# A change to a kernel

A Trainium2 kernel in raw Bass. Each change is traced through the code before it is run; then its result is given, and at the end why.

## The inputs

From the reference program:

~~~python
D_MODEL = 1024
BATCH = 1
SEQ = 1024
DEPTH = 1
N_HEADS = 8
HEAD_DIM = 64
ATTN_WIDTH = N_HEADS * HEAD_DIM
CONV_CH = D_MODEL - ATTN_WIDTH
IN_COLS = 2 * CONV_CH + 3 * ATTN_WIDTH
CONV_WIDTH = 31
ROT_DIM = HEAD_DIM // 4
ROPE_THETA = 500000.0
DILATED_PATTERNS = ((128, 1), (512, 4), (2048, 16))
N_EXPERTS = 32
TOP_K = 4
D_FF = D_MODEL
SWIGLU_LIMIT = 7.0
SWIGLU_ALPHA = 1.702
MOE_BLOCK = 128
NORM_EPS = 1e-6
kernel_name = "hybrid_conv_dilated_attn_moe_adaln"
F32 = jnp.float32
_drawn_inputs = setup_inputs
def setup_inputs(seed: int = 0) -> dict:
    key = jax.random.key(seed)
    ks = jax.random.split(key, 24)
    def nrm(k, shape, scale):
        return jax.random.normal(k, shape, F32) * scale
    x = nrm(ks[0], (BATCH, SEQ, D_MODEL), 1.0)
    c = nrm(ks[1], (BATCH, D_MODEL), 1.0)
    positions = (jax.random.randint(ks[2], (BATCH, 1), 0, 4096, dtype=jnp.int32)
                 + jnp.arange(SEQ, dtype=jnp.int32)[None, :])
    return {
        "x": x,
        "c": c,
        "positions": positions,
        "w_ada": nrm(ks[3], (DEPTH, D_MODEL, 6 * D_MODEL), 0.5 * D_MODEL ** -0.5),
        "b_ada": nrm(ks[4], (DEPTH, 6 * D_MODEL), 0.02),
        "g_mix": 1.0 + nrm(ks[5], (DEPTH, D_MODEL), 0.05),
        "w_in": nrm(ks[6], (DEPTH, D_MODEL, IN_COLS), D_MODEL ** -0.5),
        "conv_w": nrm(ks[7], (DEPTH, CONV_WIDTH, 1, CONV_CH), CONV_WIDTH ** -0.5),
        "conv_b": nrm(ks[8], (DEPTH, CONV_CH), 0.02),
        "conv_ln_g": 1.0 + nrm(ks[9], (DEPTH, CONV_CH), 0.05),
        "conv_ln_b": nrm(ks[10], (DEPTH, CONV_CH), 0.02),
        "w_out": nrm(ks[11], (DEPTH, D_MODEL, D_MODEL), D_MODEL ** -0.5),
        "g_ffn": 1.0 + nrm(ks[12], (DEPTH, D_MODEL), 0.05),
        "w_router": nrm(ks[13], (DEPTH, D_MODEL, N_EXPERTS), D_MODEL ** -0.5),
        "b_router": nrm(ks[14], (DEPTH, N_EXPERTS), 0.01),
        "w_gu": nrm(ks[15], (DEPTH, N_EXPERTS, D_MODEL, 2 * D_FF), D_MODEL ** -0.5),
        "b_gu": nrm(ks[16], (DEPTH, N_EXPERTS, 2 * D_FF), 0.02),
        "w_down": nrm(ks[17], (DEPTH, N_EXPERTS, D_FF, D_MODEL), D_FF ** -0.5),
        "b_down": nrm(ks[18], (DEPTH, N_EXPERTS, D_MODEL), 0.02),
        "g_final": 1.0 + nrm(ks[19], (D_MODEL,), 0.05),
    }
def setup_inputs(seed=0):
    import zlib
    import numpy as np
    out = dict(_drawn_inputs(seed))
    spreads = {}
    factors = {'g_mix': 3.934,
     'conv_b': 6.215,
     'conv_ln_g': 4.508,
     'conv_ln_b': 21.65,
     'b_router': 13.891,
     'b_gu': 8.0,
     'b_down': 24.442,
     'g_ffn': 2.859}
    for name, (base, spread) in spreads.items():
        noise = np.random.default_rng([zlib.crc32(name.encode()), seed]).standard_normal(out[name].shape)
        drawn = base * np.exp(spread * noise) if base else spread * noise
        out[name] = __import__('jax').numpy.asarray(drawn.astype(out[name].dtype))
    for name, factor in factors.items():
        out[name] = (out[name] * factor).astype(out[name].dtype)
    return out
~~~

## The kernel

This version passes the check below. Parts that the changes do not touch are left out, as marked.

~~~python
import math
from contextlib import ExitStack
import numpy as np
import concourse.bass as bass
from concourse import mybir
F32 = mybir.dt.float32
BF16 = mybir.dt.bfloat16
I32 = mybir.dt.int32
U32 = mybir.dt.uint32
ALU = mybir.AluOpType
ACT = mybir.ActivationFunctionType
AX_X = mybir.AxisListType.X
P = 128
T = 1024
TT = T // P
D = 1024
KD = D // P
HALF = 512
CH = 512
CT = CH // P
TAPS = 31
PADDED = T + TAPS - 1
HEADS = 8
HD = 64
ROT = 16
THETA = 500000.0
QT = HEADS * HD // P
NE = 32
TOPK = 4
LIMIT = 7.0
ALPHA = 1.702
EPS = 1e-6
PIECE = 256
SLOTS = 256
WIDTHS = tuple(range(64, SLOTS + 1, 32))
CLASSES = len(WIDTHS)
MORE = 16
VISITS = NE + MORE
NEVER = 8192.0
RING = 12
RING1 = 8
BIG = 1e30
FT = D // P
LINKS_PER_VISIT = 7
ROUND = 12582912.0
TWO_PI_A = 6.28125
TWO_PI_B = float(np.float32(round((2 * math.pi - 6.28125) * 2**20) / 2**20))
TWO_PI_C = float(2 * math.pi - TWO_PI_A - TWO_PI_B)
class Chain:
    def __init__(self, engine, sem):
        self.engine, self.sem, self.count, self.base = engine, sem, 0, 0
    def loop(self, turn, per):
        self.start, self.per = self.count, per
        self.base = turn * per
    def end(self, times):
        assert self.count - self.start == self.per, (self.count - self.start, self.per)
        self.base = (times - 1) * self.per
    def mark(self, ins):
        self.count += 1
        ins.then_inc(self.sem, 1)
    def wait(self):
        self.engine.wait_ge(self.sem, self.base + self.count)
    def __call__(self, ins):
        self.mark(ins)
        self.wait()
def decoder_layer(nc, x, c, positions, w_ada, b_ada, g_mix, w_in, conv_w, conv_b, conv_ln_g, conv_ln_b,
                  w_out, g_ffn, w_router, b_router, w_gu, b_gu, w_down, b_down, g_final, out):
    ctx = ExitStack()
    with ctx:
        def sb(name, shape, dt=F32):
            return ctx.enter_context(nc.sbuf_tensor(name, shape, dt))
        def sem(name):
            return ctx.enter_context(nc.semaphore(name))
        xn_rows = nc.dram_tensor("xn_rows", (T, D), F32).ap()
        sum_rows = nc.dram_tensor("sum_rows", (T + SLOTS, D), F32).ap()
        ring = sb("ring", [P, RING, KD, PIECE])
        high = ring[:, RING1:RING].rearrange("p s k n -> p (s k n)")
        qT = high[:, 0:QT * T].rearrange("p (f t) -> p f t", f=QT)
        kT = high[:, QT * T:2 * QT * T].rearrange("p (f t) -> p f t", f=QT)
        at_h = 0
        at_u = at_h + KD * T
        at_y = at_u + CT * PADDED
        at_v = at_y + CT * T
        at_trig = at_v + TT * HALF
        at_mask = at_trig + 2 * T
        arena = sb("arena", [P, at_mask + T])
        def part(start, size, **dims):
            view = arena[:, start:start + size]
            if dims:
                (name, n), = dims.items()
                view = view.rearrange(f"p ({name} n) -> p {name} n", **{name: n})
            return view
# ... lines 93 to 113 left out
        h2T = [part(at_v + i * D, D, k=KD) for i in range(2)]
        acc_sb = [part(at_v + 2 * D + i * D, D) for i in range(2)]
        square = part(at_trig, D)
        b_down_sb = arena[0:NE, at_trig + D:at_trig + 2 * D]
        gate2_b = part(at_u + 2 * D, D)
        g_cols = part(at_u + 3 * D, TT * NE * 4).bitcast(BF16).rearrange("p (t e n) -> p t e n", t=TT, e=NE)
        gates = part(at_mask, TT * NE, t=TT)
        place = part(at_mask + TT * NE, TT * NE, t=TT)
        g_rest = part(at_mask + 2 * TT * NE, TT * NE, t=TT)
        is_before = part(at_y, MORE * NE, o=MORE)
        more_before = part(at_y + MORE * NE, MORE * NE, o=MORE)
        xT = part(at_v, KD * SLOTS, k=KD)
        got = [part(at_v + 2 * D + b * D, D) for b in range(2)]
        actT = part(at_y, FT * SLOTS, k=FT)
        yT = part(at_y + FT * SLOTS, KD * SLOTS, k=KD)
        y_nat = [part(at_h + b * D, D) for b in range(2)]
        onehot = part(at_h + 2 * D, TT * SLOTS // 2).bitcast(BF16).rearrange("p (t n) -> p t n", t=TT)
        g_buf, u_buf, s_buf, t_buf = (part(at_h + 3 * D + i * 2 * SLOTS, 2 * SLOTS, k=2) for i in range(4))
        fin = part(at_u, 4 * D, t=4)
        fin_square = part(at_y, D)
        g_fin_b = part(at_v, D)
# ... lines 135 to 140 left out
        C_ADA, C_MIX, C_FFN, C_CB, C_LG, C_LB = 8, 56, 64, 72, 76, 80
        conv_cols = sb("conv_cols", [P, TAPS * CT])
        bgu = sb("bgu", [P, NE, 2 * FT])
# ... lines 144 to 182 left out
        bias_e = sb("bias_e", [P, 2 * FT])
# ... lines 184 to 186 left out
        look = sb("look", [P, 2, 2])
        here = sb("here", [P, 2, 2])
# ... lines 189 to 195 left out
        v_int = sb("v_int", [P, 2, VISITS + 1], I32)
        o_tmp = sb("o_tmp", [P, 4, MORE])
        n_vis = sb("n_vis", [P, 1], I32)
        bank = [ctx.enter_context(nc.psum_tensor(f"bank{i}", [P, HALF], F32)) for i in range(4)]
        wide = [ctx.enter_context(nc.psum_tensor(f"wide{i}", [P, 2 * HALF], F32)) for i in range(2)]
        def half(i):
            return bank[i][:, :] if i < 4 else wide[(i - 4) // 2][:, (i % 2) * HALF:(i % 2 + 1) * HALF]
        list_ps = half(7)[:, 0:16].rearrange("p (b n) -> p b n", b=2)
        names = """small_loaded consts_made idents_made iotas_made chain_pool chain_dve
# ... lines 205 to 209 left out
            gate2_loaded b_down_loaded mixed mix_read x1_made ssq2_made rstd2_made xn_made xn_turned h2_low h2_high
            logits_summed top_made exp4_made picked_made gatesT_made bd_summed bd_read acc_made
            placed counted settles tables_ready zeros_made
            list_made list_summed gather_ready gathered_a gathered_b x2_turned x2_made
            pair_summed g_made pair_read t_made s_made act_made y_summed y_copied y_turned y_made
            scattered_a scattered_b g_final_loaded fin_ssq fin_rstd fin_made""".split()
        S = {n: sem(n) for n in names}
        dense_loaded = [sem(f"dense_loaded{i}") for i in range(RING1)]
        x_loaded = [sem(f"x_loaded{t}") for t in range(TT)]
        x_back = [sem(f"x_back{b}") for b in range(2)]
        xn_stored = [sem(f"xn_stored{b}") for b in range(2)]
        acc_stored = [sem(f"acc_stored{b}") for b in range(2)]
        fin_loaded = [sem(f"fin_loaded{b}") for b in range(4)]
        fin_stored = [sem(f"fin_stored{b}") for b in range(4)]
        piece_loaded = [sem(f"piece_loaded{i}") for i in range(RING)]
        def columns(w, first):
            return w[:, first:first + PIECE].rearrange("(k p) n -> p k n", p=P)
        def rows(v, n=P):
            return v.rearrange("(q p) -> q p", p=n)
        dense = [(columns(w_ada, i * PIECE), "mod_summed", i + 1) for i in range(8)]
        AG = len(dense)
        dense += [(columns(w_in, first), "ag_summed", used)
                  for first, used in ((0, 7), (CH, 8), (PIECE, 15), (CH + PIECE, 16))]
        QK = len(dense)
# ... lines 234 to 237 left out
        dense += [(columns(w_ada, (20 + i) * PIECE), "gates_summed", 5 + i) for i in range(4)]
        OUT = len(dense)
        dense += [(columns(w_out, i * PIECE), "mixed", TT) for i in range(4)]
        def dense_piece(n):
            return ring[:, n % RING1]
        def ring_slot(i):
            return (i + 6) % RING
        block = ctx.enter_context(nc.Block())
        @block.sync
        def _(sp):
            for t in range(TT):
                sp.dma_start(x_in[:, t, :], x[t * P:(t + 1) * P, :]).then_inc(x_loaded[t], 16)
            for n, (src, _, _) in enumerate(dense):
                if n >= RING1:
                    sp.wait_ge(S[dense[n - RING1][1]], dense[n - RING1][2])
                sp.dma_start(dense_piece(n), src).then_inc(dense_loaded[n % RING1], 16)
            def expert_piece(e, i):
                w, first = (w_gu, (i // 2) * PIECE + (i % 2) * D) if i < 8 else (w_down, (i - 8) * PIECE)
                return w[bass.ds(e, 1), :, first:first + PIECE].rearrange("a (k p) n -> p (a k) n", p=P)
            for i in range(RING):
                slot = ring_slot(i)
                if slot < RING1:
                    last = max(n for n in range(len(dense)) if n % RING1 == slot)
                    sp.wait_ge(S[dense[last][1]], dense[last][2])
                else:
                    sp.wait_ge(S["scored"], TT * HEADS)
                sp.dma_start(ring[:, slot], expert_piece(0, i)).then_inc(piece_loaded[i], 16)
            sp.wait_ge(S["tables_ready"], 1)
            with sp.Fori(1, VISITS) as v:
                cls = sp.value_load(v_int[0:1, 1, bass.ds(v, 1)], min_val=0, max_val=CLASSES)
                with sp.If(cls > 0):
                    e = sp.value_load(v_int[0:1, 0, bass.ds(v, 1)], min_val=0, max_val=NE - 1)
                    for i in range(RING):
                        if i < 8:
                            sp.wait_ge(S["pair_summed"], v * FT + (2 * (i // 2 + 1) - FT))
                        else:
                            sp.wait_ge(S["y_summed"], v * KD + (2 * (i - 7) - KD))
                        sp.dma_start(ring[:, ring_slot(i)], expert_piece(e, i)).then_inc(piece_loaded[i], 16)
            for t in range(TT):
                sp.wait_ge(S["fin_made"], t + 1)
                sp.dma_start(out[t * P:(t + 1) * P, :], fin[:, t % 4, :]).then_inc(fin_stored[t % 4], 16)
            for b in range(4):
                sp.wait_ge(fin_stored[b], 16 * TT // 4)
        @block.gpsimd
        def _(pool):
            link = Chain(pool, S["chain_pool"])
            G = nc.gpsimd
            def diagonal(m, view, value, base, pattern):
                link(G.affine_select(out=view, in_=view, compare_op=ALU.not_equal, fill=value, base=base, pattern=pattern,
                                     channel_multiplier=1))
# ... lines 288 to 313 left out
            def rsqrt_mean(t, sums, mean, result, ready, done):
                pool.wait_ge(S[ready], t + 1)
                link(G.tensor_scalar(mean[:, t:t + 1], sums[:, t:t + 1], 1.0 / D, EPS, ALU.mult, ALU.add))
                G.tensor_tensor(result[:, t:t + 1], mean[:, t:t + 1], minus_half[:, :], ALU.pow).then_inc(S[done], 1)
            for t in range(TT):
                rsqrt_mean(t, ssq, mean_sq, rstd, "ssq_made", "rstd_made")
            def reload(t):
                pool.dma_start(x_again[:, t % 2, :], x[t * P:(t + 1) * P, :]).then_inc(x_back[t % 2], 16)
# ... lines 322 to 354 left out
            def settle(before=None):
                if before is not None:
                    pool.wait_ge(S["settles"], before)
                G.tensor_tensor(settled[:, :], minus_half[0:1, :], minus_half[0:1, :], ALU.add).then_inc(S["settles"], 1)
            def gather(n, before=None):
                pool.wait_ge(S["gather_ready"], n + 1)
                settle(before)
                for b, done in enumerate(("gathered_a", "gathered_b")):
                    pool.indirect_dma_start(got[b], None, xn_rows, bass.IndirectOffsetOnAxis(ap=gather_i[:, b:b + 1], axis=0),
                                            bounds_check=T - 1, oob_is_err=False).then_inc(S[done], 16)
            def scatter(n):
                for b, done in enumerate(("scattered_a", "scattered_b")):
                    pool.wait_ge(S["y_made"], n * 4 + (2 * b + 2))
                    settle(n * 3 + (b + 1))
                    pool.indirect_dma_start(sum_rows, bass.IndirectOffsetOnAxis(ap=scatter_i[:, b:b + 1], axis=0), y_nat[b], None,
                                            bounds_check=T + SLOTS - 1, oob_is_err=True, compute_op=ALU.add).then_inc(S[done], 16)
            gather(0)
            with pool.Fori(0, VISITS) as v:
                cls = pool.value_load(v_int[0:1, 1, bass.ds(v, 1)], min_val=0, max_val=CLASSES)
                with pool.If(cls > 0):
                    scatter(v)
                    gather(v + 1, v * 3 + 3)
            n = pool.value_load(n_vis[0:1, 0:1], min_val=NE, max_val=VISITS)
            scatter(n)
            pool.wait_ge(S["scattered_a"], n * 16 + 32)
            settle(n * 3 + 3)
            pool.wait_ge(S["scattered_b"], n * 16 + 32)
# ... lines 382 to 391 left out
        def _(act):
            A = nc.scalar
# ... lines 394 to 453 left out
            def copy_attn(qt):
                act.wait_ge(S["attn_turned"], qt + 1)
                A.copy(attnT[:, :, qt * P:(qt + 1) * P], half(3).rearrange("p (f t) -> p f t", f=QT)).then_inc(S["attn_made"], 1)
            ITEMS = TT * HEADS
# ... lines 458 to 484 left out
            def turn_x(n):
                for k in range(KD):
                    if k % 2 == 0:
                        act.wait_ge(S["x2_turned"], n * 4 + (k // 2 + 1))
                    ins = A.activation(xT[:, k, :], wide[0][:, (k % 4) * SLOTS:(k % 4 + 1) * SLOTS], ACT.Identity,
                                       scale=scale2[:, k:k + 1], bias=mod2[:, k:k + 1])
                    if k % 2:
                        ins.then_inc(S["x2_made"], 1)
            act.wait_ge(S["tables_ready"], 1)
            for m in range(2):
                A.copy(yT[:, m, 0:1], yT[:, m, 1:2]).then_inc(S["y_copied"], 1)
            turn_x(0)
            with act.Fori(0, VISITS) as v:
                cls = act.value_load(v_int[0:1, 1, bass.ds(v, 1)], min_val=0, max_val=CLASSES)
                with act.If(cls > 0):
                    for j in range(FT):
                        act.wait_ge(S["g_made"], v * FT + (j + 1))
                        A.activation(s_buf[:, j % 2, :], g_buf[:, j % 2, :], ACT.Sigmoid, scale=ALPHA).then_inc(S["s_made"], 1)
                    turn_x(v + 1)
                    for m in range(KD):
                        act.wait_ge(S["y_summed"], v * KD + (m + 1))
                        A.copy(yT[:, m, :], half(6 + m % 2)[:, 0:SLOTS]).then_inc(S["y_copied"], 1)
            for t in range(TT):
                act.wait_ge(fin_loaded[t % 4], 16 * (t // 4 + 1))
                if t >= 1:
# ... lines 510 to 512 left out
        def _(dve):
            link = Chain(dve, S["chain_dve"])
            V = nc.vector
# ... lines 516 to 640 left out
            ITEMS = TT * HEADS
# ... lines 642 to 759 left out
            link(V.tensor_copy(g_cols[:, :, :, 5], g_rest))
            for b in range(2):
                dve.wait_ge(acc_stored[b], 16 * TT // 2)
            for buf in (got[0], got[1], part(at_y, 4 * D)):
                V.memset(buf, 0.0)
            V.tensor_copy(here[:, 0, :], slot_id[:, :])
            link(V.memset(wide[1][:, :], 0.0))
            for ps in bank:
                V.memset(ps[:, :], 0.0).then_inc(S["pair_read"], 1)
            dve.wait_ge(S["pair_read"], 4)
            V.memset(o_tmp[:, 3, :], 0.0).then_inc(S["tables_ready"], 1)
            def write_list(n):
                e = dve.value_load(v_int[0:1, 0, bass.ds(n, 1)], min_val=0, max_val=NE - 1)
                V.tensor_copy(g_e[:, :, :], g_cols[:, :, bass.ds(e, 1), :].rearrange("p t a n -> p t (a n)"))
                link(V.tensor_scalar(place_e[:, :], place[:, :, bass.ds(e, 1)].rearrange("p t a -> p (t a)"),
                                     v_tab[:, 2, bass.ds(n, 1)], None, ALU.subtract))
                for t in range(TT):
                    ins = V.tensor_scalar(onehot[:, t, :], iota_b[:, :], place_e[:, t:t + 1], None, ALU.is_equal)
                ins.then_inc(S["list_made"], 1)
            def read_list(n):
                dve.wait_ge(S["list_summed"], n + 1)
                link(V.tensor_copy(list_sb[:, :, :], list_ps))
                V.tensor_tensor(look[:, 0, :], list_sb[:, :, 0], list_sb[:, :, 1], ALU.add)
                V.tensor_tensor(list_sb[:, :, 6], slot_id[:, :], list_sb[:, :, 2], ALU.mult)
                link(V.tensor_tensor(look[:, 1, :], list_sb[:, :, 3], list_sb[:, :, 4], ALU.add))
                V.tensor_tensor(list_sb[:, :, 7], slot_id[:, :], list_sb[:, :, 6], ALU.subtract)
                link(V.tensor_tensor(look[:, 1, :], look[:, 1, :], list_sb[:, :, 5], ALU.add))
                link(V.tensor_tensor(look[:, 0, :], look[:, 0, :], list_sb[:, :, 7], ALU.add))
                V.tensor_copy(gather_i[:, :], look[:, 0, :]).then_inc(S["gather_ready"], 1)
            def shift_lists(v):
                dve.wait_ge(S["scattered_a"], v * 16 + 16)
                dve.wait_ge(S["scattered_b"], v * 16 + 16)
                V.tensor_copy(scatter_i[:, :], here[:, 0, :])
                link(V.tensor_copy(gone_g[:, :], here[:, 1, :]))
            def y_out(n):
                for i in range(4):
                    b, h = i // 2, i % 2
                    dve.wait_ge(S["y_turned"], n * 4 + (i + 1))
                    hs = slice(h * HALF, (h + 1) * HALF)
                    V.scalar_tensor_tensor(out=y_nat[b][:, hs], in0=half(4 + h), scalar=gone_g[:, b:b + 1], in1=gate2_b[:, hs],
                                           op0=ALU.mult, op1=ALU.mult).then_inc(S["y_made"], 1)
            def finish_pair(v, j):
                dve.wait_ge(S["s_made"], v * FT + (j + 1))
                dve.wait_ge(S["t_made"], v * FT + (j + 1))
                V.tensor_tensor(actT[:, j, :], t_buf[:, j % 2, :], s_buf[:, j % 2, :], ALU.mult).then_inc(S["act_made"], 1)
            write_list(0)
            read_list(0)
            with dve.Fori(0, VISITS) as v:
                cls = dve.value_load(v_int[0:1, 1, bass.ds(v, 1)], min_val=0, max_val=CLASSES)
                with dve.If(cls > 0):
                    link.loop(v, LINKS_PER_VISIT)
                    e = dve.value_load(v_int[0:1, 0, bass.ds(v, 1)], min_val=0, max_val=NE - 1)
                    shift_lists(v)
                    V.tensor_copy(here[:, :, :], look[:, :, :])
                    link(V.tensor_copy(bias_e[:, :], bgu[:, bass.ds(e, 1), :].rearrange("p a j -> p (a j)")))
                    write_list(v + 1)
                    for j in range(FT):
                        if j == 2:
                            y_out(v)
                        if j == 4:
                            read_list(v + 1)
                        ps = bank[j % 4]
                        dve.wait_ge(S["pair_summed"], v * FT + (j + 1))
                        V.tensor_scalar(g_buf[:, j % 2, :], ps[:, 0:SLOTS], bias_e[:, j:j + 1], LIMIT, ALU.add,
                                        ALU.min).then_inc(S["g_made"], 1)
                        V.tensor_scalar(u_buf[:, j % 2, :], ps[:, SLOTS:2 * SLOTS], bias_e[:, FT + j:FT + j + 1], LIMIT + 1,
                                        ALU.add, ALU.min).then_inc(S["pair_read"], 1)
                        if j >= 1:
                            finish_pair(v, j - 1)
                        dve.wait_ge(S["pair_read"], v * FT + (j + 5))
                        V.scalar_tensor_tensor(out=t_buf[:, j % 2, :], in0=u_buf[:, j % 2, :], scalar=1.0 - LIMIT, in1=g_buf[:, j % 2, :],
                                               op0=ALU.max, op1=ALU.mult).then_inc(S["t_made"], 1)
                    finish_pair(v, FT - 1)
            n = dve.value_load(n_vis[0:1, 0:1], min_val=NE, max_val=VISITS)
            link.end(n)
            shift_lists(n)
# ... lines 836 to 842 left out
        def _(pe):
            M = nc.tensor
            def piece(n):
                pe.wait_ge(dense_loaded[n % RING1], 16 * (n // RING1 + 1))
                return dense_piece(n)
            def product(ps, pairs):
                pairs = list(pairs)
                for i, (w, m) in enumerate(pairs):
                    ins = M.matmul(ps, w, m, start=i == 0, stop=i == len(pairs) - 1)
                return ins
# ... lines 853 to 867 left out
            def mod_rows(first):
                for i in range(4):
                    w = piece(first + i)
                    product(wide[0][:, i * PIECE:(i + 1) * PIECE], ((c_bc[:, k, :], w[:, k, :]) for k in range(KD))).then_inc(S["gates_summed"], 1)
# ... lines 872 to 930 left out
            ITEMS = TT * HEADS
# ... lines 932 to 1019 left out
            def make_list(n):
                pe.wait_ge(S["list_made"], n + 1)
                for b in range(2):
                    ins = product(list_ps[:, b, :], ((onehot[:, t, b * P:(b + 1) * P], g_e[:, t, :]) for t in range(TT)))
                ins.then_inc(S["list_summed"], 1)
            def turn_x(n, first):
                pe.wait_ge(S["gathered_a"], n * 16 + 16)
                pe.wait_ge(S["gathered_b"], n * 16 + 16)
                for q in range(4):
                    if q >= 2:
                        pe.wait_ge(S["x2_made"], n * 4 + (q - 1))
                    elif not first:
                        pe.wait_ge(S["y_made"], n * 4 + (q - 1))
                    for k in (2 * q, 2 * q + 1):
                        for b in range(2):
                            at = (k % 4) * SLOTS + b * P
                            ins = M.transpose(wide[0][:, at:at + P], got[b][:, k * P:(k + 1) * P], ident[:, :])
                    ins.then_inc(S["x2_turned"], 1)
            def turn_y(n):
                pe.wait_ge(S["y_copied"], n * KD + 2)
                pe.wait_ge(S["x2_made"], n * 4 + 4)
                for i in range(4):
                    b, h = i // 2, i % 2
                    if i >= 2:
                        pe.wait_ge(S["y_made"], n * 4 + (i - 1))
                    for m in range(4):
                        ins = M.transpose(half(4 + h)[:, m * P:(m + 1) * P], yT[:, 4 * h + m, b * P:(b + 1) * P], ident[:, :])
                    ins.then_inc(S["y_turned"], 1)
            def visit(v, n):
                for j in range(FT):
                    if j == 0:
                        pe.wait_ge(S["x2_made"], v * 4 + 4)
                    if j == 2:
                        turn_y(v)
                    if j == 4:
                        make_list(v + 1)
                    if j % 2 == 0:
                        pe.wait_ge(piece_loaded[j], v * 16 + 16)
                        pe.wait_ge(piece_loaded[j + 1], v * 16 + 16)
                    pe.wait_ge(S["pair_read"], v * FT + (j + 1))
                    for half_p in range(2):
                        w = ring[:, ring_slot(2 * (j // 2) + half_p)]
                        ins = product(bank[j % 4][:, half_p * SLOTS:half_p * SLOTS + n],
                                      ((w[:, k, (j % 2) * P:(j % 2 + 1) * P], xT[:, k, 0:n]) for k in range(KD)))
                    ins.then_inc(S["pair_summed"], 1)
                turn_x(v + 1, False)
                pe.wait_ge(S["act_made"], v * FT + FT)
                for m in range(KD):
                    if m % 2 == 0:
                        pe.wait_ge(piece_loaded[8 + m // 2], v * 16 + 16)
                    pe.wait_ge(S["y_copied"], v * KD + (m + 1))
                    if m == 1:
                        pe.wait_ge(S["gather_ready"], v + 2)
                    w = ring[:, ring_slot(8 + m // 2)]
                    product(half(6 + m % 2)[:, 0:n],
                            ((w[:, k, (m % 2) * P:(m % 2 + 1) * P], actT[:, k, 0:n]) for k in range(FT))).then_inc(S["y_summed"], 1)
            pe.wait_ge(S["tables_ready"], 1)
            make_list(0)
            turn_x(0, True)
# ... lines 1079 to 1085 left out
_IN = ("x", "c", "positions", "w_ada", "b_ada", "g_mix", "w_in", "conv_w", "conv_b", "conv_ln_g", "conv_ln_b", "w_out", "g_ffn",
       "w_router", "b_router", "w_gu", "b_gu", "w_down", "b_down", "g_final")
_SHAPES = {"x": (T, D), "w_ada": (D, 6 * D), "w_in": (D, 2 * CH + 3 * HEADS * HD), "w_out": (D, D), "w_router": (D, NE),
           "w_gu": (NE, D, 2 * D), "w_down": (NE, D, D), "b_down": (NE, D)}
def kernel(**inputs):
# ... lines 1091 to 1094 left out
    for name in _IN:
# ... lines 1096 to 1098 left out
        views.append(nc.dram_tensor(f"in_{name}", a.shape, mybir.dt.from_np(a.dtype), kind="ExternalInput").ap())
    out = nc.dram_tensor("out", (T, D), F32, kind="ExternalOutput").ap()
# ... lines 1101 to 1104 left out
~~~

## The check

Each version is built for the chip and then run in the instruction-level simulator with its race detector on. The run must end, and the outputs must be finite and agree with the reference within bounds. A version can fail by a data race, a semaphore race, a deadlock, NaN or inf, wrong values, a read of memory that it has not written, or a refusal by the build. The simulator fills memory that was never written with NaN and refuses most reads of bytes that still belong to an earlier tile.

## Change 1, to the kernel above

~~~diff
--- before.py
+++ after.py
@@ -4,6 +4,7 @@
 import concourse.bass as bass
 from concourse import mybir
 F32 = mybir.dt.float32
+F32R = mybir.dt.float32r
 BF16 = mybir.dt.bfloat16
 I32 = mybir.dt.int32
 U32 = mybir.dt.uint32
@@ -37,10 +38,15 @@
 MORE = 16
 VISITS = NE + MORE
 NEVER = 8192.0
-RING = 12
-RING1 = 8
+PIECES = 12
+RING = 8
+RAW = 4
+UNIT = 128
+UNITS = PIECES * PIECE // UNIT
+PAIRS = 8
 BIG = 1e30
 FT = D // P
+FEW = 128
 LINKS_PER_VISIT = 7
 ROUND = 12582912.0
 TWO_PI_A = 6.28125
@@ -52,6 +58,8 @@
     def loop(self, turn, per):
         self.start, self.per = self.count, per
         self.base = turn * per
+    def again(self):
+        self.count = self.start
     def end(self, times):
         assert self.count - self.start == self.per, (self.count - self.start, self.per)
         self.base = (times - 1) * self.per
@@ -73,19 +81,27 @@
             return ctx.enter_context(nc.semaphore(name))
         xn_rows = nc.dram_tensor("xn_rows", (T, D), F32).ap()
         sum_rows = nc.dram_tensor("sum_rows", (T + SLOTS, D), F32).ap()
-        ring = sb("ring", [P, RING, KD, PIECE])
-        high = ring[:, RING1:RING].rearrange("p s k n -> p (s k n)")
-        qT = high[:, 0:QT * T].rearrange("p (f t) -> p f t", f=QT)
-        kT = high[:, QT * T:2 * QT * T].rearrange("p (f t) -> p f t", f=QT)
+        with ExitStack() as dense_only:
+            ring = dense_only.enter_context(nc.sbuf_tensor("ring", [P, RING, KD, PIECE], F32))
+            qk = dense_only.enter_context(nc.sbuf_tensor("qk", [P, 2, QT, T], F32))
+            first_part = dense_only.enter_context(nc.sbuf_tensor("first_part", [P, KD * T], F32))
+        qT, kT = qk[:, 0], qk[:, 1]
+        raw = sb("raw", [P, RAW, KD, PIECE])
+        w_hi = sb("w_hi", [P, PAIRS, KD, UNIT], F32R)
+        w_lo = sb("w_lo", [P, PAIRS, KD, UNIT], F32R)
+        x_hi = sb("x_hi", [P, KD, SLOTS], F32R)
+        x_lo = sb("x_lo", [P, KD, SLOTS], F32R)
+        act_hi = sb("act_hi", [P, FT, SLOTS], F32R)
+        act_lo = sb("act_lo", [P, FT, SLOTS], F32R)
         at_h = 0
         at_u = at_h + KD * T
         at_y = at_u + CT * PADDED
         at_v = at_y + CT * T
         at_trig = at_v + TT * HALF
         at_mask = at_trig + 2 * T
-        arena = sb("arena", [P, at_mask + T])
+        arena = sb("arena", [P, at_mask + T - at_u])
         def part(start, size, **dims):
-            view = arena[:, start:start + size]
+            view = first_part[:, start:start + size] if start < at_u else arena[:, start - at_u:start - at_u + size]
             if dims:
                 (name, n), = dims.items()
                 view = view.rearrange(f"p ({name} n) -> p {name} n", **{name: n})
@@ -114,7 +130,7 @@
         h2T = [part(at_v + i * D, D, k=KD) for i in range(2)]
         acc_sb = [part(at_v + 2 * D + i * D, D) for i in range(2)]
         square = part(at_trig, D)
-        b_down_sb = arena[0:NE, at_trig + D:at_trig + 2 * D]
+        b_down_sb = arena[0:NE, at_trig + D - at_u:at_trig + 2 * D - at_u]
         gate2_b = part(at_u + 2 * D, D)
         g_cols = part(at_u + 3 * D, TT * NE * 4).bitcast(BF16).rearrange("p (t e n) -> p t e n", t=TT, e=NE)
         gates = part(at_mask, TT * NE, t=TT)
@@ -122,13 +138,12 @@
         g_rest = part(at_mask + 2 * TT * NE, TT * NE, t=TT)
         is_before = part(at_y, MORE * NE, o=MORE)
         more_before = part(at_y + MORE * NE, MORE * NE, o=MORE)
-        xT = part(at_v, KD * SLOTS, k=KD)
+        xT = part(at_u, KD * SLOTS, k=KD)
+        y_nat = [part(at_v + b * D, D) for b in range(2)]
         got = [part(at_v + 2 * D + b * D, D) for b in range(2)]
-        actT = part(at_y, FT * SLOTS, k=FT)
-        yT = part(at_y + FT * SLOTS, KD * SLOTS, k=KD)
-        y_nat = [part(at_h + b * D, D) for b in range(2)]
-        onehot = part(at_h + 2 * D, TT * SLOTS // 2).bitcast(BF16).rearrange("p (t n) -> p t n", t=TT)
-        g_buf, u_buf, s_buf, t_buf = (part(at_h + 3 * D + i * 2 * SLOTS, 2 * SLOTS, k=2) for i in range(4))
+        yT = part(at_y, KD * SLOTS, k=KD)
+        g_buf, u_buf, s_buf, t_buf = (part(at_y + KD * SLOTS + i * 2 * SLOTS, 2 * SLOTS, k=2) for i in range(4))
+        onehot = part(at_trig, TT * SLOTS // 2).bitcast(BF16).rearrange("p (t n) -> p t n", t=TT)
         fin = part(at_u, 4 * D, t=4)
         fin_square = part(at_y, D)
         g_fin_b = part(at_v, D)
@@ -210,18 +225,18 @@
             gate2_loaded b_down_loaded mixed mix_read x1_made ssq2_made rstd2_made xn_made xn_turned h2_low h2_high
             logits_summed top_made exp4_made picked_made gatesT_made bd_summed bd_read acc_made
             placed counted settles tables_ready zeros_made
-            list_made list_summed gather_ready gathered_a gathered_b x2_turned x2_made
-            pair_summed g_made pair_read t_made s_made act_made y_summed y_copied y_turned y_made
+            list_made list_summed gather_ready gathered_a gathered_b x2_turned x2_made x_hi_made x_lo_made
+            w_hi_made w_lo_dve w_lo_pool pair_summed g_made pair_read t_made s_made p_made act_made y_summed y_copied y_turned y_made
             scattered_a scattered_b g_final_loaded fin_ssq fin_rstd fin_made""".split()
         S = {n: sem(n) for n in names}
-        dense_loaded = [sem(f"dense_loaded{i}") for i in range(RING1)]
+        dense_loaded = [sem(f"dense_loaded{i}") for i in range(RING)]
         x_loaded = [sem(f"x_loaded{t}") for t in range(TT)]
         x_back = [sem(f"x_back{b}") for b in range(2)]
         xn_stored = [sem(f"xn_stored{b}") for b in range(2)]
         acc_stored = [sem(f"acc_stored{b}") for b in range(2)]
         fin_loaded = [sem(f"fin_loaded{b}") for b in range(4)]
         fin_stored = [sem(f"fin_stored{b}") for b in range(4)]
-        piece_loaded = [sem(f"piece_loaded{i}") for i in range(RING)]
+        raw_loaded = [sem(f"raw_loaded{i}") for i in range(RAW)]
         def columns(w, first):
             return w[:, first:first + PIECE].rearrange("(k p) n -> p k n", p=P)
         def rows(v, n=P):
@@ -238,41 +253,55 @@
         dense += [(columns(w_ada, (20 + i) * PIECE), "gates_summed", 5 + i) for i in range(4)]
         OUT = len(dense)
         dense += [(columns(w_out, i * PIECE), "mixed", TT) for i in range(4)]
-        def dense_piece(n):
-            return ring[:, n % RING1]
-        def ring_slot(i):
-            return (i + 6) % RING
+        def dense_slot(n):
+            return (n + 2) % RING
+        def piece_of(u):
+            return (2 * (u // 4) + u % 2, (u // 2) % 2) if u < 2 * FT else (8 + (u - 2 * FT) // 2, u % 2)
+        def on_pool(u):
+            return u % 4 == 3
+        def made_dve(u):
+            return u + 1 - (u + 1) // 4
+        def made_pool(u):
+            return (u + 1) // 4
+        def unit_raw(u):
+            i, h = piece_of(u)
+            return raw[:, i % RAW, :, h * UNIT:(h + 1) * UNIT]
+        DVE_UNITS, POOL_UNITS = made_dve(UNITS - 1), made_pool(UNITS - 1)
+        few_classes = WIDTHS.index(FEW) + 1
         block = ctx.enter_context(nc.Block())
         @block.sync
         def _(sp):
             for t in range(TT):
                 sp.dma_start(x_in[:, t, :], x[t * P:(t + 1) * P, :]).then_inc(x_loaded[t], 16)
             for n, (src, _, _) in enumerate(dense):
-                if n >= RING1:
-                    sp.wait_ge(S[dense[n - RING1][1]], dense[n - RING1][2])
-                sp.dma_start(dense_piece(n), src).then_inc(dense_loaded[n % RING1], 16)
+                if n >= RING:
+                    sp.wait_ge(S[dense[n - RING][1]], dense[n - RING][2])
+                sp.dma_start(ring[:, dense_slot(n)], src).then_inc(dense_loaded[n % RING], 16)
             def expert_piece(e, i):
                 w, first = (w_gu, (i // 2) * PIECE + (i % 2) * D) if i < 8 else (w_down, (i - 8) * PIECE)
                 return w[bass.ds(e, 1), :, first:first + PIECE].rearrange("a (k p) n -> p (a k) n", p=P)
-            for i in range(RING):
-                slot = ring_slot(i)
-                if slot < RING1:
-                    last = max(n for n in range(len(dense)) if n % RING1 == slot)
-                    sp.wait_ge(S[dense[last][1]], dense[last][2])
+            for i in range(RAW):
+                last = max(n for n in range(len(dense)) if dense_slot(n) == i)
+                sp.wait_ge(S[dense[last][1]], dense[last][2])
+                sp.dma_start(raw[:, i], expert_piece(0, i)).then_inc(raw_loaded[i], 16)
+            def load(v, e, i):
+                old = (i - RAW) % PIECES
+                last = max(u for u in range(UNITS) if piece_of(u)[0] == old)
+                if on_pool(last):
+                    sp.wait_ge(S["w_lo_pool"], v * POOL_UNITS + made_pool(last))
                 else:
-                    sp.wait_ge(S["scored"], TT * HEADS)
-                sp.dma_start(ring[:, slot], expert_piece(0, i)).then_inc(piece_loaded[i], 16)
+                    sp.wait_ge(S["w_lo_dve"], v * DVE_UNITS + made_dve(last))
+                sp.dma_start(raw[:, i % RAW], expert_piece(e, i)).then_inc(raw_loaded[i % RAW], 16)
             sp.wait_ge(S["tables_ready"], 1)
-            with sp.Fori(1, VISITS) as v:
+            with sp.Fori(0, VISITS) as v:
                 cls = sp.value_load(v_int[0:1, 1, bass.ds(v, 1)], min_val=0, max_val=CLASSES)
                 with sp.If(cls > 0):
                     e = sp.value_load(v_int[0:1, 0, bass.ds(v, 1)], min_val=0, max_val=NE - 1)
-                    for i in range(RING):
-                        if i < 8:
-                            sp.wait_ge(S["pair_summed"], v * FT + (2 * (i // 2 + 1) - FT))
-                        else:
-                            sp.wait_ge(S["y_summed"], v * KD + (2 * (i - 7) - KD))
-                        sp.dma_start(ring[:, ring_slot(i)], expert_piece(e, i)).then_inc(piece_loaded[i], 16)
+                    for i in range(RAW, PIECES):
+                        load(v, e, i)
+                    following = sp.value_load(v_int[0:1, 0, bass.ds(v + 1, 1)], min_val=0, max_val=NE - 1)
+                    for i in range(RAW):
+                        load(v, following, i)
             for t in range(TT):
                 sp.wait_ge(S["fin_made"], t + 1)
                 sp.dma_start(out[t * P:(t + 1) * P, :], fin[:, t % 4, :]).then_inc(fin_stored[t % 4], 16)
@@ -356,6 +385,15 @@
                 if before is not None:
                     pool.wait_ge(S["settles"], before)
                 G.tensor_tensor(settled[:, :], minus_half[0:1, :], minus_half[0:1, :], ALU.add).then_inc(S["settles"], 1)
+            def split_low(v, u):
+                pool.wait_ge(S["w_lo_dve"], v * DVE_UNITS + made_dve(u - 1))
+                pool.wait_ge(S["w_hi_made"], v * UNITS + (u + 1))
+                G.tensor_tensor(w_lo[:, u % PAIRS], unit_raw(u), w_hi[:, u % PAIRS], ALU.subtract).then_inc(S["w_lo_pool"], 1)
+            def split_act(v, j, width):
+                pool.wait_ge(S["p_made"], v * FT + (j + 1))
+                link(G.tensor_tensor(act_hi[:, j, 0:width], t_buf[:, j % 2, 0:width], t_buf[:, j % 2, 0:width], ALU.max))
+                G.tensor_tensor(act_lo[:, j, 0:width], t_buf[:, j % 2, 0:width], act_hi[:, j, 0:width],
+                                ALU.subtract).then_inc(S["act_made"], 1)
             def gather(n, before=None):
                 pool.wait_ge(S["gather_ready"], n + 1)
                 settle(before)
@@ -369,11 +407,29 @@
                     pool.indirect_dma_start(sum_rows, bass.IndirectOffsetOnAxis(ap=scatter_i[:, b:b + 1], axis=0), y_nat[b], None,
                                             bounds_check=T + SLOTS - 1, oob_is_err=True, compute_op=ALU.add).then_inc(S[done], 16)
             gather(0)
+            for u in range(PAIRS):
+                if on_pool(u):
+                    split_low(0, u)
             with pool.Fori(0, VISITS) as v:
                 cls = pool.value_load(v_int[0:1, 1, bass.ds(v, 1)], min_val=0, max_val=CLASSES)
-                with pool.If(cls > 0):
-                    scatter(v)
-                    gather(v + 1, v * 3 + 3)
+                link.loop(v, FT)
+                for width, holds in ((FEW, (cls > 0) & (cls <= few_classes)), (SLOTS, cls > few_classes)):
+                    link.again()
+                    with pool.If(holds):
+                        for j in range(FT):
+                            if j == 3:
+                                scatter(v)
+                            if j == 5:
+                                gather(v + 1, v * 3 + 3)
+                            if j >= 1:
+                                split_act(v, j - 1, width)
+                            for u in (2 * j + PAIRS, 2 * j + PAIRS + 1):
+                                if on_pool(u):
+                                    split_low(v, u)
+                        split_act(v, FT - 1, width)
+                        for u in range(PAIRS):
+                            if on_pool(u):
+                                split_low(v + 1, u)
             n = pool.value_load(n_vis[0:1, 0:1], min_val=NE, max_val=VISITS)
             scatter(n)
             pool.wait_ge(S["scattered_a"], n * 16 + 32)
@@ -490,20 +546,33 @@
                                        scale=scale2[:, k:k + 1], bias=mod2[:, k:k + 1])
                     if k % 2:
                         ins.then_inc(S["x2_made"], 1)
+                act.wait_ge(S["x2_made"], n * 4 + 4)
+                A.copy(x_hi[:, :, :], xT[:, :, :]).then_inc(S["x_hi_made"], 1)
+            def split_high(v, u):
+                i = piece_of(u)[0]
+                act.wait_ge(raw_loaded[i % RAW], v * (16 * PIECES // RAW) + 16 * (i // RAW + 1))
+                A.copy(w_hi[:, u % PAIRS], unit_raw(u)).then_inc(S["w_hi_made"], 1)
             act.wait_ge(S["tables_ready"], 1)
             for m in range(2):
                 A.copy(yT[:, m, 0:1], yT[:, m, 1:2]).then_inc(S["y_copied"], 1)
-            turn_x(0)
+            for u in range(PAIRS):
+                split_high(0, u)
+                if u == PAIRS // 2 - 1:
+                    turn_x(0)
             with act.Fori(0, VISITS) as v:
                 cls = act.value_load(v_int[0:1, 1, bass.ds(v, 1)], min_val=0, max_val=CLASSES)
-                with act.If(cls > 0):
-                    for j in range(FT):
-                        act.wait_ge(S["g_made"], v * FT + (j + 1))
-                        A.activation(s_buf[:, j % 2, :], g_buf[:, j % 2, :], ACT.Sigmoid, scale=ALPHA).then_inc(S["s_made"], 1)
-                    turn_x(v + 1)
-                    for m in range(KD):
-                        act.wait_ge(S["y_summed"], v * KD + (m + 1))
-                        A.copy(yT[:, m, :], half(6 + m % 2)[:, 0:SLOTS]).then_inc(S["y_copied"], 1)
+                for width, holds in ((FEW, (cls > 0) & (cls <= few_classes)), (SLOTS, cls > few_classes)):
+                    with act.If(holds):
+                        for j in range(FT):
+                            act.wait_ge(S["g_made"], v * FT + (j + 1))
+                            A.activation(s_buf[:, j % 2, 0:width], g_buf[:, j % 2, 0:width], ACT.Sigmoid, scale=ALPHA).then_inc(S["s_made"], 1)
+                            split_high(v, 2 * j + PAIRS)
+                            split_high(v, 2 * j + PAIRS + 1)
+                        turn_x(v + 1)
+                        for m in range(KD):
+                            act.wait_ge(S["y_summed"], v * KD + (m + 1))
+                            A.copy(yT[:, m, 0:width], half(6 + m % 2)[:, 0:width]).then_inc(S["y_copied"], 1)
+                            split_high(v + 1, m)
             for t in range(TT):
                 act.wait_ge(fin_loaded[t % 4], 16 * (t // 4 + 1))
                 if t >= 1:
@@ -760,7 +829,7 @@
             link(V.tensor_copy(g_cols[:, :, :, 5], g_rest))
             for b in range(2):
                 dve.wait_ge(acc_stored[b], 16 * TT // 2)
-            for buf in (got[0], got[1], part(at_y, 4 * D)):
+            for buf in (got[0], got[1], part(at_y, KD * SLOTS)):
                 V.memset(buf, 0.0)
             V.tensor_copy(here[:, 0, :], slot_id[:, :])
             link(V.memset(wide[1][:, :], 0.0))
@@ -798,38 +867,60 @@
                     hs = slice(h * HALF, (h + 1) * HALF)
                     V.scalar_tensor_tensor(out=y_nat[b][:, hs], in0=half(4 + h), scalar=gone_g[:, b:b + 1], in1=gate2_b[:, hs],
                                            op0=ALU.mult, op1=ALU.mult).then_inc(S["y_made"], 1)
-            def finish_pair(v, j):
+            def finish_pair(v, j, width):
                 dve.wait_ge(S["s_made"], v * FT + (j + 1))
                 dve.wait_ge(S["t_made"], v * FT + (j + 1))
-                V.tensor_tensor(actT[:, j, :], t_buf[:, j % 2, :], s_buf[:, j % 2, :], ALU.mult).then_inc(S["act_made"], 1)
+                V.tensor_tensor(t_buf[:, j % 2, 0:width], t_buf[:, j % 2, 0:width], s_buf[:, j % 2, 0:width],
+                                ALU.mult).then_inc(S["p_made"], 1)
+            def split_low(v, u):
+                if not on_pool(u):
+                    dve.wait_ge(S["w_hi_made"], v * UNITS + (u + 1))
+                    V.tensor_tensor(w_lo[:, u % PAIRS], unit_raw(u), w_hi[:, u % PAIRS], ALU.subtract).then_inc(S["w_lo_dve"], 1)
+            def split_x(n):
+                dve.wait_ge(S["x_hi_made"], n + 1)
+                V.tensor_tensor(x_lo[:, :, :], xT[:, :, :], x_hi[:, :, :], ALU.subtract).then_inc(S["x_lo_made"], 1)
             write_list(0)
             read_list(0)
+            for u in range(PAIRS):
+                split_low(0, u)
+                if u == PAIRS // 2 - 1:
+                    split_x(0)
             with dve.Fori(0, VISITS) as v:
                 cls = dve.value_load(v_int[0:1, 1, bass.ds(v, 1)], min_val=0, max_val=CLASSES)
-                with dve.If(cls > 0):
-                    link.loop(v, LINKS_PER_VISIT)
-                    e = dve.value_load(v_int[0:1, 0, bass.ds(v, 1)], min_val=0, max_val=NE - 1)
-                    shift_lists(v)
-                    V.tensor_copy(here[:, :, :], look[:, :, :])
-                    link(V.tensor_copy(bias_e[:, :], bgu[:, bass.ds(e, 1), :].rearrange("p a j -> p (a j)")))
-                    write_list(v + 1)
-                    for j in range(FT):
-                        if j == 2:
-                            y_out(v)
-                        if j == 4:
-                            read_list(v + 1)
-                        ps = bank[j % 4]
-                        dve.wait_ge(S["pair_summed"], v * FT + (j + 1))
-                        V.tensor_scalar(g_buf[:, j % 2, :], ps[:, 0:SLOTS], bias_e[:, j:j + 1], LIMIT, ALU.add,
-                                        ALU.min).then_inc(S["g_made"], 1)
-                        V.tensor_scalar(u_buf[:, j % 2, :], ps[:, SLOTS:2 * SLOTS], bias_e[:, FT + j:FT + j + 1], LIMIT + 1,
-                                        ALU.add, ALU.min).then_inc(S["pair_read"], 1)
-                        if j >= 1:
-                            finish_pair(v, j - 1)
-                        dve.wait_ge(S["pair_read"], v * FT + (j + 5))
-                        V.scalar_tensor_tensor(out=t_buf[:, j % 2, :], in0=u_buf[:, j % 2, :], scalar=1.0 - LIMIT, in1=g_buf[:, j % 2, :],
-                                               op0=ALU.max, op1=ALU.mult).then_inc(S["t_made"], 1)
-                    finish_pair(v, FT - 1)
+                link.loop(v, LINKS_PER_VISIT)
+                for width, holds in ((FEW, (cls > 0) & (cls <= few_classes)), (SLOTS, cls > few_classes)):
+                    link.again()
+                    with dve.If(holds):
+                        e = dve.value_load(v_int[0:1, 0, bass.ds(v, 1)], min_val=0, max_val=NE - 1)
+                        shift_lists(v)
+                        V.tensor_copy(here[:, :, :], look[:, :, :])
+                        link(V.tensor_copy(bias_e[:, :], bgu[:, bass.ds(e, 1), :].rearrange("p a j -> p (a j)")))
+                        write_list(v + 1)
+                        for j in range(FT):
+                            if j == 2:
+                                y_out(v)
+                            if j == 4:
+                                read_list(v + 1)
+                            ps = bank[j % 4]
+                            dve.wait_ge(S["pair_summed"], v * FT + (j + 1))
+                            V.tensor_scalar(g_buf[:, j % 2, 0:width], ps[:, 0:width], bias_e[:, j:j + 1], LIMIT, ALU.add,
+                                            ALU.min).then_inc(S["g_made"], 1)
+                            V.tensor_scalar(u_buf[:, j % 2, 0:width], ps[:, SLOTS:SLOTS + width], bias_e[:, FT + j:FT + j + 1], LIMIT + 1,
+                                            ALU.add, ALU.min).then_inc(S["pair_read"], 1)
+                            if j >= 1:
+                                finish_pair(v, j - 1, width)
+                            if j >= 2:
+                                dve.wait_ge(S["act_made"], v * FT + (j - 1))
+                            dve.wait_ge(S["pair_read"], v * FT + (j + 5))
+                            V.scalar_tensor_tensor(out=t_buf[:, j % 2, 0:width], in0=u_buf[:, j % 2, 0:width], scalar=1.0 - LIMIT,
+                                                   in1=g_buf[:, j % 2, 0:width], op0=ALU.max, op1=ALU.mult).then_inc(S["t_made"], 1)
+                            split_low(v, 2 * j + PAIRS)
+                            split_low(v, 2 * j + PAIRS + 1)
+                        finish_pair(v, FT - 1, width)
+                        for m in range(PAIRS):
+                            split_low(v + 1, m)
+                            if m == 2:
+                                split_x(v + 1)
             n = dve.value_load(n_vis[0:1, 0:1], min_val=NE, max_val=VISITS)
             link.end(n)
             shift_lists(n)
@@ -843,8 +934,8 @@
         def _(pe):
             M = nc.tensor
             def piece(n):
-                pe.wait_ge(dense_loaded[n % RING1], 16 * (n // RING1 + 1))
-                return dense_piece(n)
+                pe.wait_ge(dense_loaded[n % RING], 16 * (n // RING + 1))
+                return ring[:, dense_slot(n)]
             def product(ps, pairs):
                 pairs = list(pairs)
                 for i, (w, m) in enumerate(pairs):
@@ -1045,34 +1136,35 @@
                     for m in range(4):
                         ins = M.transpose(half(4 + h)[:, m * P:(m + 1) * P], yT[:, 4 * h + m, b * P:(b + 1) * P], ident[:, :])
                     ins.then_inc(S["y_turned"], 1)
+            def unit_split(v, u):
+                if on_pool(u):
+                    pe.wait_ge(S["w_lo_pool"], v * POOL_UNITS + made_pool(u))
+                else:
+                    pe.wait_ge(S["w_lo_dve"], v * DVE_UNITS + made_dve(u))
+            def split_product(ps, u, hi, lo, n):
+                s = u % PAIRS
+                return product(ps, ((w[:, s, k, :], m[:, k, 0:n]) for k in range(KD) for w, m in ((w_hi, hi), (w_hi, lo), (w_lo, hi))))
             def visit(v, n):
                 for j in range(FT):
                     if j == 0:
-                        pe.wait_ge(S["x2_made"], v * 4 + 4)
+                        pe.wait_ge(S["x_lo_made"], v + 1)
                     if j == 2:
                         turn_y(v)
                     if j == 4:
                         make_list(v + 1)
-                    if j % 2 == 0:
-                        pe.wait_ge(piece_loaded[j], v * 16 + 16)
-                        pe.wait_ge(piece_loaded[j + 1], v * 16 + 16)
                     pe.wait_ge(S["pair_read"], v * FT + (j + 1))
                     for half_p in range(2):
-                        w = ring[:, ring_slot(2 * (j // 2) + half_p)]
-                        ins = product(bank[j % 4][:, half_p * SLOTS:half_p * SLOTS + n],
-                                      ((w[:, k, (j % 2) * P:(j % 2 + 1) * P], xT[:, k, 0:n]) for k in range(KD)))
+                        unit_split(v, 2 * j + half_p)
+                        ins = split_product(bank[j % 4][:, half_p * SLOTS:half_p * SLOTS + n], 2 * j + half_p, x_hi, x_lo, n)
                     ins.then_inc(S["pair_summed"], 1)
                 turn_x(v + 1, False)
                 pe.wait_ge(S["act_made"], v * FT + FT)
                 for m in range(KD):
-                    if m % 2 == 0:
-                        pe.wait_ge(piece_loaded[8 + m // 2], v * 16 + 16)
+                    unit_split(v, 2 * FT + m)
                     pe.wait_ge(S["y_copied"], v * KD + (m + 1))
                     if m == 1:
                         pe.wait_ge(S["gather_ready"], v + 2)
-                    w = ring[:, ring_slot(8 + m // 2)]
-                    product(half(6 + m % 2)[:, 0:n],
-                            ((w[:, k, (m % 2) * P:(m % 2 + 1) * P], actT[:, k, 0:n]) for k in range(FT))).then_inc(S["y_summed"], 1)
+                    split_product(half(6 + m % 2)[:, 0:n], 2 * FT + m, act_hi, act_lo, n).then_inc(S["y_summed"], 1)
             pe.wait_ge(S["tables_ready"], 1)
             make_list(0)
             turn_x(0, True)
~~~

### Trace

1. Diff, in order:
   - Constants: F32R; PIECES 12, RING 8, RAW 4, UNITS 24, PAIRS 8, FEW 128.
   - `Chain.again` resets `count` to `start`.
   - `ring`, `qk` and `first_part` are allocated in `dense_only` and closed. Then come `raw`, `w_hi`, `w_lo`, `x_hi`, `x_lo`, `act_hi`, `act_lo`. The arena loses its first 8192 words.
   - `xT`, `y_nat`, `yT`, `g_buf`..`t_buf` and `onehot` move; `actT` goes.
   - Semaphores `x_hi_made`, `x_lo_made`, `w_hi_made`, `w_lo_dve`, `w_lo_pool`, `p_made`, `raw_loaded` arrive.
   - SP loads go through `raw`. Pool gets `split_low`, `split_act` and a looped `link`. ACT gets `split_high` and the x_hi copy. DVE gets `split_low`, `split_x` and two width branches. PE runs three float32r products per k.

2. Space, in bytes per partition. Dense: 65536 + 32768 + 32768 = 131072. Expert: raw 32768, w_hi 32768, w_lo 32768, four of 8192 = 131072. The two overlay exactly. Arena is 15480 x 4 = 61920, total 192992. Before it was 98304 + 94688 = 192992. No growth.

3. Does an early `raw` load hit dense data? `raw` covers ring slots 0..3. The w_out pieces are the last four dense pieces. The hidden pieces complete 24 + 10 + 4 = 38 if all ada and w_in columns are loaded, so w_out n = 34..37 gives `(n + 2) % RING` = 4..7. SP takes the last user of slot i from `dense` itself and waits for it, whatever the count. `w_hi`, `w_lo`, `x_hi` and `act_hi` are written only downstream of `tables_ready`. Closed by that wait.

4. Arena overlays. xT at_u..at_u+2048, gate2_b from +2048, g_cols +3072..4096, at_y = at_u+4216. yT takes at_y..+2048 and the four buffers take +2048..4096 = at_v. y_nat at_v..+2048, got +2048..4096 = at_trig, onehot 1024 words there. These do not overlap. yT is zeroed by `part(at_y, KD * SLOTS)`, and PE transposes read all its columns only after that.

5. Narrow width: `few_classes` = index 2 + 1 = 3, so classes 64, 96, 128 use width 128. PE reads `act_hi[:, k, 0:n]` with n <= width, all written by `split_act`. The stale columns of banks and of wide[1] start at zero by memset. Closed.

6. Raw ring counts. Each slot gets 3 loads a visit, 48 increments; `v * 48 + 16 * (i // 4 + 1)` matches. Piece 4 replaces piece 0 (units 0, 2) and waits w_lo_dve >= 18v + 3. Piece 5 replaces piece 1 (units 1, 3) and waits w_lo_pool >= 6v + 1; Pool's unit 3 first waits w_lo_dve for unit 2, which covers unit 1. Piece 0 of the next visit waits unit 17, piece 3 waits unit 23 on Pool. The per-visit totals of 18 and 6 agree.

7. Can w_hi slot reuse overtake PE? ACT writes unit 2j + 8 after `g_made` j + 1, which follows `pair_summed` j + 1, so units 2j and 2j+1 are done. Unit m of the next visit is written after `y_summed` m + 1. DVE and Pool write w_lo only after the new `w_hi_made`. PE consumed the old w_lo after `unit_split`. Closed.

8. x and act buffers. The x_hi copy waits `x2_made` n*4 + 4, after PE's `turn_x(v + 1)`, which stands behind all j products; the Trainium skill has matmuls complete in program order. t_buf at j >= 2 waits `act_made` j - 1, the count after `split_act(j - 2)`. For j = 0, 1 of the next visit PE's `act_made` wait of 8 stands before the new `pair_summed`. Closed.

9. Is there a cycle inside a visit? Pool at j = 3 scatters, needing y_made 4, produced at DVE j = 2. DVE j = 4 needs act_made 3, from `split_act(2)` after that scatter. The gather at Pool j = 5 needs `read_list` at the start of DVE j = 4. Pool unit 19 needs DVE unit 18 at the end of j = 5, which needs act_made 4, issued at Pool j = 4. Unit 23 needs unit 22 at DVE j = 7, which needs act_made 6 from Pool j = 6. No cycle. Settles: 1 after gather(0), then 3 per visit, matching `v * 3 + 3`.

10. Operands: ACT, DVE and Pool touch SBUF for the splits, and no Pool operand is in PSUM. All three producers write the F32R tensors directly. The hi*hi + hi*lo + lo*hi sum keeps precision near fp32.

11. Chains. On DVE, `link.loop(v, 7)` is paired after the loop with `link.end(n)`, giving base (n - 1) * 7. On Pool, `link.loop(v, FT)` is new. After the first branch count = start + 8, and `again` resets it for the second. Inside visit v the waits are start + 8v + i, which is right. Is there an `end` afterwards? The Pool tail is `n = pool.value_load(...)`, `scatter(n)`, the waits and settle, with no `link.end(n)`. Lines 382 to 391 are unchanged. Before the change no Pool loop set `start` or `per`, so an `end` there would have raised an error in the passing code. So base stays `v * 8` with v the finished loop's counter.

12. Does the tail use `link`? The lines are left out. Printed evidence: `fin_ssq` and `fin_rstd` are semaphores between engines. `rsqrt_mean` on Pool takes its sums and semaphores as arguments, and calls `link(G.tensor_scalar(...))`. ACT and DVE have only three and seven hidden lines for the final phase. The final reciprocal root therefore most likely runs through Pool's `rsqrt_mean`.

13. Numbers for that case. `chain_pool` really holds start + 8n + 1 after the first such link. The wait asks for start + 8 + 8v + 1 with v 47 or 48, that is at least start + 385. This equals the real count only for n = 48. `n_vis` counts 32 experts plus overflows past 256 slots, with a mean of 128 tokens per expert, so n is normally well below 48. Nothing raises `chain_pool` further. `fin_rstd` never comes, and `fin_made` and SP's output wait starve with it.

14. Weighing. Splits, slots and visit order close by the named waits. The remaining fault is the Pool chain base left in loop form after the loop. It depends on an unseen tail that printed names make likely. The forecast is a hang in the final normalisation. A refusal of the stale loop register is less likely. If the tail never links, the riskiest access is the `raw` reload, closed by the w_lo waits.

Verdict before the run: it deadlocks (chance of passing: 32 in 100).

### Result

The version was refused by the build.

~~~text
AssertionError: tensor_tensor on nc.gpsimd: max with in0 dt.float32, in1 dt.float32 and out dt.float32r has no Pool-engine datapath: with a floating-point out the Pool engine runs only pow, or add, subtract and mult on floating-point inputs (neuron-cc: NCC_IBIR766 "the Pool engine only supports pow/add/subtract/mult for float TensorTensor", or NCC_IXCG966 / NCC_IXCG083 when in0 is a 32- or 64-bit integer); use nc.vector.tensor_tensor
  line 1193, in kernel: decoder_layer(nc, *views, out)
  line 310, in decoder_layer: @block.gpsimd
  line 425, in _: split_act(v, j - 1, width)
  line 394, in split_act: link(G.tensor_tensor(act_hi[:, j, 0:width], t_buf[:, j % 2, 0:width], t_buf[:, j % 2, 0:width], ALU.max))
~~~

## Trying a fix

The build refuses the first instruction of `split_act`: `G.tensor_tensor` with `ALU.max`, in0 and in1 float32, out float32r. By the message, a floating-point Pool `tensor_tensor` runs only pow, add, subtract and mult. The max of `t_buf` with itself was meant to write the value rounded into `act_hi`; the change added that line. The `split_low` subtract before it in trace order was accepted. A repair has to write the same value with permitted arithmetic. `G.tensor_scalar` with mult then add is the form `rsqrt_mean` already uses on Pool, and keeping it there leaves every count alone. As steps 11 to 13 found, the Pool chain also lacks `link.end(n)`, which DVE has; the unprinted tail likely links, so its base must become (n - 1) * 8.

~~~diff
--- before.py
+++ after.py
@@ -392,5 +392,5 @@
             def split_act(v, j, width):
                 pool.wait_ge(S["p_made"], v * FT + (j + 1))
-                link(G.tensor_tensor(act_hi[:, j, 0:width], t_buf[:, j % 2, 0:width], t_buf[:, j % 2, 0:width], ALU.max))
+                link(G.tensor_scalar(act_hi[:, j, 0:width], t_buf[:, j % 2, 0:width], 1.0, 0.0, ALU.mult, ALU.add))
                 G.tensor_tensor(act_lo[:, j, 0:width], t_buf[:, j % 2, 0:width], act_hi[:, j, 0:width],
                                 ALU.subtract).then_inc(S["act_made"], 1)
@@ -432,4 +432,5 @@
                                 split_low(v + 1, u)
             n = pool.value_load(n_vis[0:1, 0:1], min_val=NE, max_val=VISITS)
+            link.end(n)
             scatter(n)
             pool.wait_ge(S["scattered_a"], n * 16 + 32)
~~~

Multiplying by 1.0 and adding 0.0 keeps the value and rounds it only at the float32r output, so `act_lo` still holds the remainder. Each branch marks eight links, so `end` finds 8 and a later wait asks for start + 8n plus its own count. Semaphore totals and space stay. The risk is a fault in the ACT, DVE or PE blocks, which the refusal kept from being built, or in the unseen tail; the printed waits there look closed. Chance of passing: 72 in 100.

The patched version passed the check.

The pass confirms that Pool accepts mult and add into `act_hi`, and that the results stay within bounds; the patched version was not run on a chip. The first hunk cures the fault and gives up no overlap or count. A copy on ACT or DVE would change waits or counts. `link.end(n)` was not tested alone: it rests on a guess that the left-out tail links, so its need is not proven.

## Why change 1 failed

The deciding rule comes from the builder's message: an operation is allowed or refused for an engine together with the dtypes of its operands, and Pool's `tensor_tensor` has no max with a floating-point output. Before the change the printed Pool `tensor_tensor` calls used only `ALU.pow` and `ALU.add`, and `actT` was written on DVE without a split, so the rule was not touched.

The added `link.end(n)` concerns another matter, the base of the Pool chain after the loop; the message does not mention it.

On a chip. The build refuses this version, so no program exists and nothing reaches a chip.

The trace in hindsight. Step 10 stopped short. What it says of PSUM and of the producers holds, but it did not check the operation against the engine, though the line with `ALU.max` and a float32r output was printed.

Steps 11 to 13 predicted a hang from the missing `link.end(n)`. The patched version adds that line and so does not have the stale base, but no run shows the hang: the refusal came first, and the line was not tested alone. Step 13's "n is normally well below 48" was estimated, not counted. Step 14 was wrong to call the chain base "the remaining fault", since the max in `split_act` was open, and it considered a refusal only through a "stale loop register".

Step 3 reached 38 pieces from counts partly hidden; its closure does not rest on that number.

To carry over. When a change adds a Pool `tensor_tensor` with a floating-point output, check the ALU operation itself, not only the operands' memory: the builder's message admits only pow, or add, subtract and mult on floating-point inputs.
